# A change to a kernel

A Trainium2 kernel in raw Bass. Each change is traced through the code before it is run; then its result is given, and at the end why.

## The inputs

From the reference program:

~~~python
D_MODEL = 1024
BATCH = 1
SEQ = 256
DEPTH = 2
N_HEADS = 16
HEAD_DIM = D_MODEL // N_HEADS
N_KV_HEADS = 4
GROUP = N_HEADS // N_KV_HEADS
ROT_DIM = HEAD_DIM // 4
ROPE_THETA = 500000.0
WINDOW = 128
BLOCK = 128
CONV_WIDTH = D_MODEL
CONV_K = 3
D_FF = -(-8 * D_MODEL // (3 * 256)) * 256
Q_W = N_HEADS * HEAD_DIM
KV_W = N_KV_HEADS * HEAD_DIM
IN_COLS = Q_W + 2 * KV_W + 3 * CONV_WIDTH + 2 * D_MODEL
RMS_EPS = 1e-6
NEG_INF = -1e30
CHUNK = 64
N_A_LAYERS = DEPTH // 2
N_B_LAYERS = DEPTH - N_A_LAYERS
EPS = 1e-6
MA_HEADS = 8
MA_QK = 64
MA_V = D_MODEL // MA_HEADS
MA_CONV = 4
MA_QK_COLS = 2 * MA_HEADS * MA_QK
MA_PROJ = MA_QK_COLS + 2 * D_MODEL + 2 * MA_HEADS
SB_HEADS = 16
SB_DIM = D_MODEL // SB_HEADS
SB_BLOCK = 128
PEER_HEADS = 8
PEER_NKEYS = 128
PEER_EXPERTS = PEER_NKEYS * PEER_NKEYS
PEER_QDIM = 256
PEER_TOPK = 16
PEER_BLOCK = 128
_drawn_inputs = setup_inputs
def setup_inputs(seed=0):
    out = dict(first_inputs(seed))
    for name, value in second_inputs(seed + 1).items():
        if name != "x":
            out[name + "_2"] = value
    return out
def setup_inputs(seed=0):
    import zlib
    import numpy as np
    out = dict(_drawn_inputs(seed))
    spreads = {}
    factors = {'attn_sink': 8.0,
     'ada_b_2': 8.0,
     'norm_mix_g_2': 8.0,
     'norm_ffn_g_2': 8.0,
     'ma_hnorm_g_2': 8.0,
     'kv_ada_b_2': 8.0,
     'kv_norm_g_2': 8.0,
     'k_norm_g_2': 8.0,
     'sb_q_norm_g_2': 8.0}
    for name, (base, spread) in spreads.items():
        noise = np.random.default_rng([zlib.crc32(name.encode()), seed]).standard_normal(out[name].shape)
        drawn = base * np.exp(spread * noise) if base else spread * noise
        out[name] = __import__('jax').numpy.asarray(drawn.astype(out[name].dtype))
    for name, factor in factors.items():
        out[name] = (out[name] * factor).astype(out[name].dtype)
    return out
~~~

## The kernel

This version passes the check below. Parts that the changes do not touch are left out, as marked.

~~~python
import math
from contextlib import ExitStack
import numpy as np
import concourse.bass as bass
from concourse import mybir
F32 = mybir.dt.float32
F32R = mybir.dt.float32r
I32 = mybir.dt.int32
U32 = mybir.dt.uint32
ALU = mybir.AluOpType
ACT = mybir.ActivationFunctionType
AX = mybir.AxisListType
P = 128
D = 1024
SEQ = 256
NT = SEQ // P
KC = D // P
DEPTH = 2
# ... lines 19 to 25 left out
FC = D_FF // P
EPS = 1e-6
NEG = -1e30
R = 4
# ... lines 30 to 32 left out
CONVP_S, ATTNP_S, OUT_S, FFN_S, DOWN_S = 13, 15, 17, 19, 30
# ... lines 34 to 38 left out
D_UNITS = 4 + 4 + 4 + 4 + 4 + FC
A_UNITS = 4 + 2 + 4 + 6 + 4 + 4 + 4 + 4
G_PRE, G_FFN, CONVW = 0, KC, 2 * KC
NCOL = 2 * KC + 3 * KC
LSTM_HEADS, LSTM_QK, LSTM_V, LSTM_CONV = 8, 64, 128, 4
SB_HEADS, SB_DIM = 16, 64
PEER_HEADS, NKEYS, TOPK = 8, 128, 16
EXPERTS = NKEYS * NKEYS
ADA_CHUNKS = 2 * 6 * KC + 2 * KC
ADA_LAYER = ADA_CHUNKS // DEPTH
KV_ADA = 2 * 6 * KC
PICKS = PEER_HEADS * TOPK
RING = 8
HALF_RING = RING // 2
PART = 2
DIAGS = 8
CORE = 4
CHOICES = [[(0, 0, 2), (0, 2, 8)], [(0, 0, 8)], [(1, 0, 8)], [(1, 0, 8)]]
CHOICES_BEFORE = [0, 2, 3, 4, 5]
def counted(first, steps):
    out = []
    for name, n in steps:
# ... lines 61 to 72 stand in the diff
    return [(("core", i), CORE) for i in range(len(STICK_GROUPS[t]) + 2)]
def plan_of(t):
    out, q, step = ((3, 3, 4), (2, 2, 3))[t]
# ... lines 76 to 82 stand in the diff
N_MIX, N_FFN, N_KV, LCONV = 0, 2 * KC, 4 * KC, 5 * KC
NCOL2 = 5 * KC + LSTM_CONV * KC
# ... lines 85 to 95 stand in the diff
def build(nc, ins, out):
    ctx = ExitStack()
    with ctx:
        def sem(name):
            return ctx.enter_context(nc.semaphore(name))
        def psum(name):
            return ctx.enter_context(nc.psum_tensor(name, [P, 512], F32))
        def sb(name, shape, dt=F32, stack=ctx):
# ... lines 104 to 110 left out
        hT = sb("hT", [P, KC, SEQ])
        wring = sb("wring", [P, R, KC, COLS])
        adac = sb("adac", [P, ADA_CHUNKS])
        adal = sb("adal", [P, ADA_LAYER])
        cols2 = sb("cols2", [P, NCOL2])
        adab = sb("adab", [P, ADA_CHUNKS])
        rsb = sb("rsb", [P, 32])
        modA = sb("modA", [P, 5, KC])
# ... lines 119 to 127 left out
        def sa(name, shape, dt=F32):
# ... lines 129 to 137 left out
        def st(name, shape, dt=F32):
# ... lines 139 to 148 left out
        S = st("S", [P, 2, NT, SEQ])
# ... lines 150 to 168 left out
        grows = sb("grows", [P, 3, D])
        lstm = ExitStack()
        def sl(name, shape, dt=F32):
# ... lines 172 to 190 left out
        def se(name, shape, dt=F32):
# ... lines 192 to 205 left out
        eidx = se("eidx", [P, NT, PICKS], I32)
# ... lines 207 to 210 left out
        ring_a = wring[:, R2:R].rearrange("p r k n -> p (r k n)").rearrange("p (r d) -> p r d", d=2 * D)
        ring_b = se("ring_b", [P, HALF_RING, 2 * D])
# ... lines 213 to 219 stand in the diff
        early.close()
        qpt = cand[:, :, :].rearrange("p h (a n) -> p (h a) n", a=2)
        def sk(name, shape, dt=F32):
            return sb(name, shape, dt)
        after = sk("after", [P, P])
# ... lines 225 to 235 left out
        pd = [psum("pd0"), psum("pd1")]
# ... lines 237 to 239 left out
        w_in_slot = [sem(f"w_in_slot{i}") for i in range(R)]
        w_free = sem("w_free")
# ... lines 242 to 245 left out
        pd_full, pd_free = sem("pd_full"), sem("pd_free")
        pa_full, pa_free = sem("pa_full"), sem("pa_free")
# ... lines 248 to 254 stand in the diff
        nm_ready, p_ready = sem("nm_ready"), sem("p_ready")
        pt_full, pt_ready = sem("pt_full"), sem("pt_ready")
# ... lines 257 to 268 left out
        whi_ready, wlo_ready = sem("whi_ready"), sem("wlo_ready")
        even_half_used, down_half_used = sem("even_half_used"), sem("down_half_used")
# ... lines 271 to 276 stand in the diff
        v_ready = sem("v_ready")
        qk_pre, qk_silu = sem("qk_pre"), sem("qk_silu")
# ... lines 279 to 288 left out
        qp_ready, sc_ready, chosen = sem("qp_ready"), sem("sc_ready"), sem("chosen")
        g_arg, g_exp = sem("g_arg"), sem("g_exp")
        rows_free, wait_seen = sem("rows_free"), sem("wait_seen")
# ... lines 292 to 295 left out
        row_in = [sem(f"row_in{i}") for i in range(RING)]
# ... lines 297 to 312 left out
        def _(sp):
            for t in range(NT):
                sp.dma_start(x[:, t, :], ins["x"][0, t * P:(t + 1) * P, :]).then_inc(x_in, 16)
            sp.dma_start(ident[:, :], ins["c_ident"]).then_inc(ident_in, 16)
            def load(l, i, parts):
                sp.wait_ge(w_free, l * SLOTS_A + i + 1)
                for dst, src in parts:
                    sp.dma_start(dst, src).then_inc(w_in_slot[i % R], 16)
            def cut(w, l, c0, n, k0=0, k=KC):
                v = w[bass.ds(l, 1), k0 * P:(k0 + k) * P, c0:c0 + n]
                return v.rearrange("a (k p) n -> p (a k) n", p=P)
            def params(l):
                sp.wait_ge(cols_free, l + 1)
                sp.dma_start(cols[:, :], ins["cols_a"][bass.ds(l, 1)].rearrange("a p n -> p (a n)")).then_inc(cols_in, 16)
                sp.dma_start(sinks[:, :], ins["attn_sink"][bass.ds(l, 1), :].partition_broadcast(P).rearrange("p a h -> p (a h)")).then_inc(cols_in, 16)
            def gain(l, n):
                sp.wait_ge(gain_free[n], l + 1)
                sp.dma_start(post_gain[:, n, :], ins[("g_post_mix", "g_post_ffn")[n]][bass.ds(l, 1), :]
                             .partition_broadcast(P).rearrange("p a h -> p (a h)")).then_inc(gain_in[n], 16)
# ... lines 332 to 337 stand in the diff
                        params(l)
                    if i == 4:
                        for n in range(2):
                            gain(l, n)
                    if i < CONVP_S:
                        parts = [(slot(i), cut(ins["w_in"], l, i * COLS, COLS))]
# ... lines 344 to 346 left out
                    elif i < DOWN_S:
                        c0 = (i - FFN_S) * 256
# ... lines 349 to 354 left out
            def small_lstm():
                sp.wait_ge(x_ready, NT * (2 * DEPTH + 1))
                sp.dma_start(biglm[:, :], ins["c_biglm"]).then_inc(lstm_in, 16)
                sp.dma_start(wg[:, :, :], ins["ma_w_in_2"][0, :, 6 * COLS:6 * COLS + 16].rearrange("(k p) n -> p k n", p=P)).then_inc(lstm_in, 16)
                sp.dma_start(bif[:, :], ins["b_if"]).then_inc(lstm_in, 16)
                sp.dma_start(hng[:, :], ins["hnorm"]).then_inc(lstm_in, 16)
            def cols_of(name, n, l=0):
                w = ins[name]
# ... lines 363 to 373 stand in the diff
                sp.wait_ge(w_free, S2 + j + 1)
                sp.dma_start(slot(j), src).then_inc(w_in_slot[j % R], 16)
            sp.wait_ge(w_free, S2 + SLOTS_B + R)
            per_tile = (cols_of("kv_w_2", 4) + cols_of("sb_w_q_2", 2) + cols_of("sb_w_out_2", 2) + cols_of("peer_w_q_2", 4, 1))
            for m in range(NT * SLOTS_T):
                if m == R2:
                    sp.wait_ge(chosen, CHOICES_BEFORE[NT])
                    sp.dma_start(after[:, :], ins["c_after"]).then_inc(stick_in, 16)
                    sp.dma_start(tri[:, :], ins["c_tri"]).then_inc(stick_in, 16)
                    sp.dma_start(ones[:, :], ins["c_ones"]).then_inc(stick_in, 16)
                    sp.dma_start(qkg[:, 0, :], ins["k_norm_g_2"].rearrange("(a n) -> a n", a=1).partition_broadcast(P).rearrange("p a n -> p (a n)")).then_inc(stick_in, 16)
                    sp.dma_start(qkg[:, 1, :], ins["sb_q_norm_g_2"].partition_broadcast(P).rearrange("p a n -> p (a n)")).then_inc(stick_in, 16)
                    sp.dma_start(keysT[:, :, :], ins["keysT"][1]).then_inc(stick_in, 16)
                if m >= R2:
                    sp.wait_ge(w2_free, m - R2 + 1)
                sp.dma_start(wring[:, m % R2], per_tile[m % SLOTS_T]).then_inc(w2_in[m % R2], 16)
            for t in range(NT):
                sp.wait_ge(experts_done, NT + t + 1)
                sp.dma_start(out[0, t * P:(t + 1) * P, :], x[:, t, :]).then_inc(out_done, 16)
            sp.wait_ge(out_done, 16 * NT)
# ... lines 394 to 401 left out
        def _(pe):
            pe.sem_inc(w_free, R)
            pe.wait_ge(ident_in, 16)
            def transposes(u, base, src, dst_full):
                ring, full, free = base
                pe.wait_ge(free, u + 1)
                return [nc.tensor.transpose(ring[:, i * P:(i + 1) * P], src(i), ident[:, :]) for i in range(4)][-1].then_inc(full, 1)
            def weights(l, i):
                pe.wait_ge(w_in_slot[i % R], l * LANDED_LAYER[i % R] + landed(i))
            with pe.Fori(0, DEPTH) as l:
                nd, na, owed = [0], [0], [0]
                def used_up():
                    owed[0] += 1
                def mm(out_, lhsT, rhs, start, stop):
                    m = nc.tensor.matmul(out_, lhsT, rhs, start=start, stop=stop)
                    if owed[0] and not stop:
                        m.then_inc(w_free, 1)
                        owed[0] -= 1
                    return m
                def bank_d():
                    u = nd[0]
                    nd[0] += 1
                    pe.wait_ge(pd_free, l * D_UNITS + u + 1)
# ... lines 425 to 557 left out
                def split_row_outputs():
                    for n in range(FC, HALVES):
# ... lines 560 to 568 left out
                        for t in range(NT):
                            cut = slice(t * P, (t + 1) * P)
# ... lines 571 to 609 left out
            nd, na, owed = [DEPTH * D_UNITS], [DEPTH * A_UNITS], [0]
            def bank_d():
                u = nd[0]
                nd[0] += 1
                pe.wait_ge(pd_free, u + 1)
                return pd[u % 2]
            def bank_a():
                u = na[0]
                na[0] += 1
                pe.wait_ge(pa_free, u + 1)
                return pa[u % 2]
            def mm(out_, lhsT, rhs, start, stop):
                m = nc.tensor.matmul(out_, lhsT, rhs, start=start, stop=stop)
                if owed[0] and not stop:
                    m.then_inc(w_free, 1)
                    owed[0] -= 1
                return m
            def weights(j):
                pe.wait_ge(w_in_slot[j % R], DEPTH * LANDED_LAYER[j % R] + 16 * (j // R + 1))
# ... lines 629 to 648 left out
            def tile_columns(bank, full, src):
                for half in range(2):
                    b = bank()
                    for i in range(4):
                        c = 4 * half + i
                        m = nc.tensor.transpose(b[:, i * P:(i + 1) * P], src[:, c * P:(c + 1) * P], ident[:, :])
                    m.then_inc(full, 1)
            def gate_row(c0):
                for half in range(2):
                    b = bank_a()
                    for i in range(4):
                        c = c0 + 4 * half + i
# ... lines 661 to 676 stand in the diff
                        for k in range(KC):
# ... lines 678 to 686 stand in the diff
                row_unit(bank_d(), 7, 0, hT, pd_full, weights)
                pe.wait_ge(yT_ready, 2)
                row_unit(bank_d(), 6, 1, hT, pd_full)
                columns_of_tile(0)
                row_unit(bank_d(), 7, 1, hT, pd_full)
                pe.wait_ge(thT_ready, 1)
                queries(0, 0)
                rows_back(0)
                queries(0, 1)
                pe.wait_ge(experts_in, 32)
# ... lines 697 to 711 stand in the diff
                owed[0] = 0
                gate_row(8 * KC)
            def rows_back(t):
                for half in range(2):
                    b = bank_a()
                    for i in range(4):
                        m = nc.tensor.transpose(b[:, i * P:(i + 1) * P], hT[:, 4 * half + i, t * P:(t + 1) * P], ident[:, :])
                    m.then_inc(pa_full, 1)
            def key_bank(q, q4):
                b = bank_a()
                for i in range(4):
                    hp = 4 * q4 + i
                    m = nc.tensor.matmul(b[:, i * P:(i + 1) * P], q(hp), keysT[:, hp % 2, :], start=True, stop=True)
                m.then_inc(pa_full, 1)
            def key_scores(q):
                for q4 in range(4):
                    key_bank(q, q4)
            for t in range(NT):
# ... lines 730 to 735 stand in the diff
                col_unit(bank_d(), s // 2, s % 2, hT, pd_full)
            pe.wait_ge(lstm_in, 64)
            for g in range(2):
                for k in range(KC):
                    m = mm(pr[0][0:LSTM_HEADS, g * SEQ:(g + 1) * SEQ], wg[:, k, g * LSTM_HEADS:(g + 1) * LSTM_HEADS], hT[:, k, :],
# ... lines 741 to 747 left out
            for i in range(4):
                src = (gg, gm)[i // 2]
# ... lines 750 to 774 left out
            def gate_half(h):
# ... lines 776 to 779 left out
                for k in range(KC // 2 * (h % 2), KC // 2 * (h % 2 + 1)):
                    m = mm(gate_bank[-1][:, :], hT[:, k, t * P:(t + 1) * P], slot(j)[:, k, :], k == 0, k == KC - 1)
                if not first:
                    m.then_inc(pd_full, 1)
                    owed[0] += t
            for h in range(LSTM_HEADS + 1):
                if h < LSTM_HEADS:
                    lstm_scores(h)
# ... lines 788 to 794 stand in the diff
            multiplied_rows = [0]
            def weighted(tt, k, late=True):
                while multiplied_rows[0] < tt * PICKS + (multiplied(k) if late else k):
                    q = multiplied_rows[0]
                    multiplied_rows[0] += 1
                    if q % PICKS == 0 and tt:
                        pe.wait_ge(sums_read, tt)
                    pe.wait_ge(diag_ready, q + 1)
                    for half in range(2):
                        m = nc.tensor.matmul(pr[half][:, :], diag[:, q % DIAGS, :], row(q)[:, D + half * 512:D + (half + 1) * 512],
                                             start=(q % PICKS == 0), stop=(q % PICKS == PICKS - 1))
                    m.then_inc(rows_free, 1)
                if k == PICKS:
                    pe.drain().then_inc(sums_full, 1)
            def weights2(m):
                pe.wait_ge(w2_in[m % R2], 16 * (m // R2 + 1))
# ... lines 811 to 819 left out
            def second_layer(t):
                m0, cut = t * SLOTS_T, slice(t * P, (t + 1) * P)
# ... lines 822 to 827 left out
                for j in range(6):
                    src = hkT[:, :, :] if j < 4 else hT[:, :, cut]
# ... lines 830 to 916 left out
        def _(act):
# ... lines 918 to 929 left out
            with act.Fori(0, DEPTH) as l:
                na = [0]
                def take():
                    u = na[0]
                    na[0] += 1
                    act.wait_ge(pa_full, l * A_UNITS + u + 1)
                    return pa[u % 2][:, :]
                def row_squares(n):
                    nc.scalar.preload_act_table_set(ROOTS)
                    for k, (t, half) in enumerate(ROWS_BY[n]):
# ... lines 940 to 945 left out
                        else:
                            nc.scalar.activation(rsm[:, t:t + 1], ssm[:, t, 1:2], ACT.Abs_reciprocal_sqrt, bias=ms[:, t:t + 1],
                                                 scale=1.0 / D).then_inc(ssm_ready, 1)
# ... lines 949 to 962 left out
                for s in range(16):
                    i = CC_S + s // 2
                    j = s % 4
                    dst = {0: ccT, 2: sga, 3: sgb}.get(s // 4)
# ... lines 967 to 987 left out
                def upper_parts(h):
                    i = FFN_S + h // 2
                    if h % 2 == 0:
                        act.wait_ge(w_in_slot[i % R], l * LANDED_LAYER[i % R] + landed(i))
# ... lines 992 to 996 left out
                    nc.scalar.copy(whi[:, h % 2, ks, :], raw).then_inc(whi_ready, 1)
# ... lines 998 to 1002 left out
                for u in range(FC):
                    if u % 2 == 0:
                        upper_parts(u + 2)
                    act.wait_ge(pd_full, l * D_UNITS + 20 + u + 1)
                    act.wait_ge(silu_free, l * FC + u + 1)
                    nc.scalar.activation(silu[:, u % 2, :], pd[u % 2][:, 0:SEQ], ACT.Silu).then_inc(silu_ready, 1)
# ... lines 1009 to 1016 left out
            def take():
                u = na[0]
                na[0] += 1
                act.wait_ge(pa_full, u + 1)
                return pa[u % 2][:, :]
            def flat(v):
                return v.rearrange("p c n -> p (c n)")
            def experts_first():
# ... lines 1025 to 1027 left out
                def query(t, j):
                    nc.scalar.copy(flat(qp0[:, t, 4 * j:4 * j + 4, :]), take()).then_inc(pa_free, 1)
                    act.drain().then_inc(qp_ready, 1)
                def key(t, q4):
                    nc.scalar.copy(flat((sc, sc1)[t][:, 4 * q4:4 * q4 + 4, :]), take()).then_inc(pa_free, 1)
                    act.drain().then_inc(sc_ready, 1)
                query(0, 0)
                rows_back(0)
                query(0, 1)
# ... lines 1037 to 1054 stand in the diff
                if seeded:
                    act.drain()
                    nc.scalar.activation(rsx[:, t:t + 1], ssx[:, t:t + 1], ACT.Abs_reciprocal_sqrt, bias=EPS, scale=1.0 / D)
                act.drain().then_inc(tss_ready, 1)
            def rows_back(t):
                for half in range(2):
                    nc.scalar.copy(hrow[:, t, half * 512:(half + 1) * 512], take()).then_inc(pa_free, 1)
            def exponents(n, t, h0, h1):
                act.wait_ge(g_arg, n + 1)
                nc.scalar.activation(wexp[:, t, h0:h1], wexp[:, t, h0:h1], ACT.Exp).then_inc(g_exp, 1)
            gated = [0]
            def gelus(tt, k):
                while gated[0] < (tt * PICKS + k) // PART:
                    g = gated[0]
                    gated[0] += 1
                    p = g * PART % PICKS
                    act.wait_ge(dots_ready, g + 1)
                    nc.scalar.activation(gel[:, p:p + PART], dots[:, p:p + PART], ACT.Gelu)
                    act.drain()
                    for i in range(p, p + PART):
                        nc.scalar.activation(gel[:, i:i + 1], gel[:, i:i + 1], ACT.Copy,
                                             scale=wexp[:, g * PART // PICKS % NT, i // TOPK, i % TOPK:i % TOPK + 1])
                    act.drain()
                    for q in range(g * PART, (g + 1) * PART):
# ... lines 1079 to 1084 stand in the diff
            nc.scalar.activation(gl[:, :], ge[:, :], ACT.Ln, bias=1.0).then_inc(if_log, 1)
            def silu_columns(j):
                act.wait_ge(qk_pre, j + 1)
                nc.scalar.activation(qkT[:, 2 * j:2 * j + 2, :], qkT[:, 2 * j:2 * j + 2, :], ACT.Silu).then_inc(qk_silu, 1)
            def v_rows(j, t):
                nc.scalar.copy(vaug[:, t, 4 * j:4 * j + 4, 0:LSTM_V], take().rearrange("p (h v) -> p h v", v=LSTM_V)).then_inc(pa_free, 1)
# ... lines 1091 to 1100 left out
            nc.scalar.activation(gm[:, :], gm[:, :], ACT.Exp, scale=-1.0).then_inc(if_exp, 1)
            for h in range(LSTM_HEADS + 1):
                if h < LSTM_HEADS:
                    act.wait_ge(d_pre, h + 1)
                    nc.scalar.activation(Dt[:, h % 2, :], Dt[:, h % 2, :], ACT.Exp, scale=-1.0).then_inc(d_ready, 1)
                if h:
# ... lines 1107 to 1111 left out
                    m.then_inc(pa_free, 1)
                    act.drain()
                if h and h % 2 == 0:
                    u = DEPTH * D_UNITS + 8 + h // 2 - 1
                    j, t = (h // 2 - 1) // NT, (h // 2 - 1) % NT
                    act.wait_ge(pd_full, u + 1)
                    nc.scalar.copy(so[:, t, j * 512:(j + 1) * 512], pd[u % 2][:, :]).then_inc(pd_free, 1)
# ... lines 1119 to 1126 stand in the diff
                    b = take()
                    for i in range(4):
                        c = 4 * half + i
                        m = nc.scalar.activation(hT[:, c, t * P:(t + 1) * P], b[:, i * P:(i + 1) * P], ACT.Copy, scale=hng[:, c:c + 1])
                    m.then_inc(pa_free, 1)
                act.drain().then_inc(yT_ready, 1)
            experts_first()
            gelus(0, PLAN[0]["part", 7])
# ... lines 1135 to 1139 left out
            def second_layer(t):
                tile_squares(t, experts_done)
                cut = slice(t * P, (t + 1) * P)
                tt, at = 1 + t, PLAN[1 + t]
                gelus(tt, at["col1"])
                for n, dst in enumerate((krow[:, :], vrow[:, t], qrow[:, :])):
                    for j in range(2):
                        nc.scalar.copy(dst[:, j * 512:(j + 1) * 512], take()).then_inc(pa_free, 1)
# ... lines 1148 to 1150 left out
                for dst in (skT[:, :, cut], sqT(t)):
                    for half in range(2):
                        nc.scalar.copy(dst[:, 4 * half:4 * half + 4, :], take().rearrange("p (c n) -> p c n", n=P)).then_inc(pa_free, 1)
# ... lines 1154 to 1156 left out
                for i in range(len(groups) + 2):
                    gelus(tt, at["core", i])
                    nc.scalar.preload_act_table_set("natural_log_exp_and_others")
                    if i < len(groups):
# ... lines 1161 to 1167 left out
                        nc.scalar.activation(az[:, r, :], az[:, r, :], ACT.Ln, bias=1.0).then_inc(sL_ready, 1)
# ... lines 1169 to 1172 left out
                for half in range(2):
                    nc.scalar.copy(xn[:, t, half * 512:(half + 1) * 512], take()).then_inc(pa_free, 1)
                act.drain().then_inc(ty_rows, 1)
                gelus(tt, at["o"])
                for half in range(2):
                    nc.scalar.copy(hT[:, 4 * half:4 * half + 4, cut], take().rearrange("p (c n) -> p c n", n=P)).then_inc(pa_free, 1)
# ... lines 1179 to 1183 left out
                for j in range(4):
                    nc.scalar.copy(flat(qpt[:, 4 * j:4 * j + 4, :]), take()).then_inc(pa_free, 1)
                    gelus(tt, at["q", j])
                act.drain().then_inc(qp_ready, 1)
                for j in range(4):
                    nc.scalar.copy(flat(sc[:, 4 * j:4 * j + 4, :]), take()).then_inc(pa_free, 1)
# ... lines 1190 to 1198 left out
        def _(pool):
            pool.wait_ge(c_ready, 1)
            with pool.Fori(0, ADA_CHUNKS // 2) as i:
                for a in range(2):
                    pool.wait_ge(ada_free, 2 * i + a + 1)
                    pool.sem_inc(wait_seen, 1)
                    pool.dma_start(aring[:, a, :], ins["ada_rows"][bass.ds(2 * i + a, 1)].rearrange("a p n -> p (a n)")).then_inc(ada_in[a], 16)
# ... lines 1206 to 1221 stand in the diff
            dve.sem_inc(cols_free, 1)
            for n in range(2):
# ... lines 1224 to 1263 left out
            with dve.Fori(0, DEPTH) as l:
                nd = [0]
                nada = [0]
                def modulation(n):
                    for _ in range(n):
                        j = nada[0]
                        nada[0] += 1
                        dve.wait_ge(ada_in[j % 2], 16 * (ADA_LAYER // 2) * l + 16 * (j // 2) + 16)
                        nc.vector.tensor_tensor_reduce(out=aring[:, j % 2, :], in0=aring[:, j % 2, :], in1=crow[:, :], scale=1.0, scalar=0.0,
                                                       op0=ALU.mult, op1=ALU.add, accum_out=adal[:, j:j + 1]).then_inc(ada_free, 1)
                def take():
                    u = nd[0]
                    nd[0] += 1
                    dve.wait_ge(pd_full, l * D_UNITS + u + 1)
                    return pd[u % 2]
# ... lines 1279 to 1282 left out
                def norm(n, g):
                    normed_rows(2 * l + n)
                    for t in range(NT):
                        cut = slice(t * P, (t + 1) * P)
# ... lines 1287 to 1298 left out
                def add_rows(n):
                    dve.wait_ge(gain_in[n], 16 * l + 16)
                    for t in range(NT):
# ... lines 1302 to 1304 left out
                        for half in range(2):
                            cut = slice(half * 512, (half + 1) * 512)
# ... lines 1307 to 1402 left out
                for j in range(4):
# ... lines 1404 to 1407 left out
                    nc.vector.tensor_tensor(v, b[:, :], v, ALU.mult).then_inc(pd_free, 1)
# ... lines 1409 to 1411 left out
                for j in range(4):
# ... lines 1413 to 1415 left out
                    nc.vector.tensor_tensor(v, b[:, :], v, ALU.mult).then_inc(pd_free, 1)
# ... lines 1417 to 1425 left out
                for u in range(FC):
# ... lines 1427 to 1431 left out
                    nc.vector.tensor_tensor(f, b[:, SEQ:2 * SEQ], silu[:, u % 2, :], ALU.mult).then_inc(pd_free, 1)
# ... lines 1433 to 1438 left out
                        lower_parts(u + 2)
                    modulation(1)
# ... lines 1441 to 1449 stand in the diff
                u = nd[0]
# ... lines 1451 to 1458 stand in the diff
                return adac[:, c:c + KC]
            for n in range(5):
                c = KV_ADA + KC if n == 4 else ((n // 2) * 6 + 3 * (n % 2) + 1) * KC
                g = N_KV if n == 4 else (N_MIX, N_FFN)[n % 2] + (n // 2) * KC
                nc.vector.scalar_tensor_tensor(modA[:, n, :], adac[:, c:c + KC], 1.0, cols2[:, g:g + KC], ALU.add, ALU.mult)
            dve.drain()
            dve.sem_inc(mod_ready, 1)
            def norm(n, outs):
# ... lines 1467 to 1481 stand in the diff
                b = take()
                nc.vector.tensor_tensor(xn[:, t, c], b[:, :], grows[:, g, c], ALU.mult).then_inc(pd_free, 1)
            def gated_sum(t, done):
                dve.drain()
                nc.vector.tensor_tensor(x[:, t, :], x[:, t, :], xn[:, t, :], ALU.add).then_inc(done, 1)
# ... lines 1487 to 1500 left out
            def tile_modulated(outs, between=lambda n: None):
                for half in range(2):
                    b = take()
                    for m, dst in outs:
                        for i in range(4):
                            c = 4 * half + i
                            nc.vector.tensor_scalar(dst[:, c, :], b[:, i * P:(i + 1) * P], modA[:, m, c:c + 1], shift(m)[:, c:c + 1],
                                                    ALU.mult, ALU.add)
                    dve.drain()
                    dve.sem_inc(pd_free, 1)
                    between(2)
                dve.sem_inc(thT_ready, 1)
# ... lines 1513 to 1530 left out
            for j in range(KC // 2):
                b = take()
                nc.vector.tensor_copy(preT[:, 2 * j:2 * j + 2, LSTM_CONV - 1:], b[:, :].rearrange("p (c n) -> p c n", c=2)).then_inc(pd_free, 1)
# ... lines 1534 to 1541 left out
            for j in range(KC // 2):
                for k in range(LSTM_CONV):
                    for c in range(2):
                        cc = 2 * j + c
                        w = cols2[:, LCONV + LSTM_CONV * cc + k:LCONV + LSTM_CONV * cc + k + 1]
                        dst = qkT[:, cc, :] if k == LSTM_CONV - 1 else lcv[:, c, :]
# ... lines 1548 to 1612 left out
            tile_normed(0, 0, True)
            gated_half(1, 0, 0)
            tile_modulated([(1, hT[:, :, 0:P])])
# ... lines 1616 to 1622 stand in the diff
                dve.drain()
                spread()
                for i in heads:
                    nc.vector.max_index(idxs(i)[:, 0:8], vals(i)[:, 0:8], src(i))
                    nc.vector.match_replace(src(i), vals(i)[:, 0:8], src(i), -3e38)
# ... lines 1628 to 1637 left out
            def choose(n, t, spread=lambda: None):
# ... lines 1639 to 1678 left out
                nc.vector.tensor_reduce(wsum[:, h], wexp[:, t, h], AX.X, ALU.add)
                dve.drain()
                nc.vector.reciprocal(wsum[:, h], wsum[:, h])
                dve.drain()
                nc.vector.tensor_tensor(wexp[:, t, h], wexp[:, t, h], wsum[:, h].unsqueeze(2).to_broadcast([P, nh, TOPK]), ALU.mult)
# ... lines 1684 to 1690 stand in the diff
                    m.then_inc(dots_ready, 1)
            def picks(tt, k):
# ... lines 1693 to 1702 left out
            def finish(tt):
                t = tt % NT
                if tt + 1 < DEPTH * NT:
                    picks(tt + 1, PLAN[tt + 1]["first"])
                dve.wait_ge(sums_full, tt + 1)
                for half in range(2):
                    c = slice(half * 512, (half + 1) * 512)
                    nc.vector.tensor_tensor(xn[:, t, c], pr[half][:, :], grows[:, 1 + tt // NT, c], ALU.mult)
                dve.drain()
                dve.sem_inc(sums_read, 1)
                nc.vector.tensor_tensor(x[:, t, :], x[:, t, :], xn[:, t, :], ALU.add)
# ... lines 1714 to 1719 stand in the diff
            finish(0)
            def second_layer(t):
                tt, at = 1 + t, PLAN[1 + t]
                cut = slice(t * P, (t + 1) * P)
# ... lines 1724 to 1813 left out
def kernel(**inputs):
# ... lines 1815 to 1831 left out
    arrays, ins = {}, {}
    for name, v in sent.items():
        arrays[f"in_{name}"] = np.ascontiguousarray(v)
        ins[name] = nc.dram_tensor(f"in_{name}", v.shape, mybir.dt.from_np(v.dtype), kind="ExternalInput").ap()
# ... lines 1836 to 1838 left out
~~~

## The check

Each version is built for the chip and then run in the instruction-level simulator with its race detector on. The run must end, and the outputs must be finite and agree with the reference within bounds. A version can fail by a data race, a semaphore race, a deadlock, NaN or inf, wrong values, a read of memory that it has not written, or a refusal by the build. The simulator fills memory that was never written with NaN and refuses most reads of bytes that still belong to an earlier tile. The race detector takes semaphore waits and drains, with what follows from them, as order. Queue order serves between TensorE's matmuls and transposes, except in the row-tile case below; on another engine it does not order a compute instruction's write after an earlier compute instruction's read, whatever the distance. It also counts as data races, when nothing orders them, two engines on one PSUM bank and 32-partition quadrant, reads included; two matmuls from different row tiles of one tiling mode into one bank and quadrant; and two Pool instructions in which different Q7 cores both read or both write the same 16 partitions, the cores being counted from each operand's start partition. A wait on an engine's compute instruction covers its earlier compute instructions. Most reads of SBUF or PSUM bytes last written under another tensor's name are refused, padding included.

## Change 1, to the kernel above

~~~diff
--- before.py
+++ after.py
@@ -61,12 +61,6 @@
         first += n
         out.append((name, first))
     return dict(out)
-def entry(q):
-    return q % HALF_RING if q < RING else q % RING
-def ring_use(q):
-    return sum(entry(i) == entry(q) for i in range(q + 1))
-def ring_last(q):
-    return max([i for i in range(max(0, q - RING), q) if entry(i) == entry(q)], default=-1)
 def choice(name, n):
     return [((name, i), n) for i in range(11)]
 def groups_of(t):
@@ -76,7 +70,7 @@
     return counted(0, [("first", 2), ("norm", 2), ("cols", 4), ("col0", 2), ("col1", 2)] + [(("in", j), 3) for j in range(6)]
                    + [("heads", 2)] + groups_of(t) + [("o", 2), ("out0", out), ("out1", out), ("fnorm", 2), ("fcols", 2), ("fcol0", 1), ("fcol1", 1)]
                    + [(("q", j), q) for j in range(4)] + [("keys", 2)] + choice("choose", step))
-EARLY = (0, 2, 4, 6)
+ORDER_1, EARLY = (2, 3, 0, 1), (0, 2, 4, 8)
 def multiplied(k):
     return k if k == PICKS else max(0, (k - 1) // PART * PART)
 S2 = DEPTH * SLOTS_A
@@ -85,11 +79,11 @@
 PEER_A_UNITS = 4 + 8 + 8 + 2
 LSTM_A_UNITS = 6 + 4 + LSTM_HEADS + 4
 TILE_A_UNITS = 10 + 2 + 2 + 2 + 4 + 4
-SLOTS_B, R2, SLOTS_T = 16, 2, 12
+SLOTS_B, KEPT, R2, SLOTS_T = 14, 12, 2, 12
 STICK_GROUPS = [[[h + p + 2 * i for i in range(4)] for h in (0, 8) for p in range(2)],
                 [[h + p + 2 * i for i in range(2)] for h in (0, 4, 8, 12) for p in range(2)]]
 STICK_BEFORE = [0, len(STICK_GROUPS[0])]
-PLAN = [counted(0, [(("part", i), n) for i, n in enumerate((0, 2, 2, 2, 2, 2, 2, 3, 3, 3, 3))] + choice("choose", 4)),
+PLAN = [counted(0, [(("part", i), n) for i, n in enumerate((2, 2, 2, 2, 2, 2, 2, 2, 3, 3, 3))] + choice("choose", 4)),
         plan_of(0), plan_of(1), {"first": 2}]
 assert max(max(p.values()) for p in PLAN) <= PICKS
 STICK_FULL = [DEPTH * A_UNITS + LSTM_A_UNITS + PEER_A_UNITS + TILE_A_UNITS * t + 11 for t in range(NT)]
@@ -213,7 +207,7 @@
         diag = junk[:, :].rearrange("p (r n) -> p r n", n=P)
         assert DIAGS * P == D
         def row(q):
-            return (ring_b, ring_a)[entry(q) // HALF_RING][:, entry(q) % HALF_RING, :]
+            return (ring_b, ring_a)[q % RING // HALF_RING][:, q % HALF_RING, :]
         early = ExitStack()
         qp0 = sb("qp0", [P, NT, 2 * PEER_HEADS, P], F32, early)
         sc1 = sb("sc1", [P, 2 * PEER_HEADS, NKEYS], F32, early)
@@ -248,7 +242,7 @@
         x_ready = sem("x_ready")
         ss_ready = sem("ss_ready")
         xn_ready = sem("xn_ready")
-        hT_ready = sem("hT_ready")
+        hT_ready, hT_upper = sem("hT_ready"), sem("hT_upper")
         rope_done = sem("rope_done")
         qk_ready = sem("qk_ready")
         sc_full, sc_seen, sc_read = sem("sc_full"), sem("sc_seen"), sem("sc_read")
@@ -271,6 +265,7 @@
         out_done = sem("out_done")
         c_in, c_ready = sem("c_in"), sem("c_ready")
         ada_in, ada_free, ada_ready = [sem("ada_in0"), sem("ada_in1")], sem("ada_free"), sem("ada_ready")
+        adab_in = sem("adab_in")
         cols2_in, lstm_in, stick_in, experts_in = sem("cols2_in"), sem("lstm_in"), sem("stick_in"), sem("experts_in")
         mod_ready = sem("mod_ready")
         grows_ready = sem("grows_ready")
@@ -332,6 +327,7 @@
             sp.dma_start(crow[:, :], ins["c_2"].partition_broadcast(P).rearrange("p a n -> p (a n)")).then_inc(c_in, 16)
             sp.dma_start(mask8[:, :, :], ins["c_mask8"]).then_inc(const_in, 16)
             sp.dma_start(cs[:, :, :, :], ins["c_cs"]).then_inc(const_in, 16)
+            sp.dma_start(adab[:, :], ins["ada_bias"]).then_inc(adab_in, 16)
             with sp.Fori(0, DEPTH) as l:
                 for i in range(SLOTS_A):
                     if i == 0:
@@ -363,11 +359,10 @@
                 w = w[l] if len(w.shape) == 3 else w
                 return [w[:, c * COLS:(c + 1) * COLS].rearrange("(k p) n -> p k n", p=P) for c in range(n)]
             sp.dma_start(cols2[:, :], ins["cols_b"]).then_inc(cols2_in, 16)
-            sp.dma_start(adab[:, :], ins["ada_bias"]).then_inc(cols2_in, 16)
-            for j, src in enumerate(cols_of("ma_w_in_2", 6) + cols_of("ma_w_out_2", 2) + 2 * cols_of("peer_w_q_2", 4)):
+            for j, src in enumerate(cols_of("ma_w_in_2", 6) + cols_of("ma_w_out_2", 2) + cols_of("peer_w_q_2", 4) + cols_of("peer_w_q_2", 2)):
                 if j == R:
                     small_lstm()
-                if j == SLOTS_B - 4:
+                if j == KEPT - 1:
                     sp.wait_ge(mixed, 1)
                     sp.dma_start(keysT[:, :, :], ins["keysT"][0]).then_inc(experts_in, 16)
                     sp.dma_start(iota[:, :], ins["c_iota"]).then_inc(experts_in, 16)
@@ -661,16 +656,12 @@
                         m = nc.tensor.matmul(b[:, i * P:(i + 1) * P], adac[:, c:c + 1].to_broadcast([P, P]), ident[:, :],
                                              start=True, stop=True)
                     m.then_inc(pa_full, 1)
-            def gate_rows():
-                pe.wait_ge(mod_ready, 1)
-                for c0 in (2 * KC, 5 * KC, 11 * KC):
-                    gate_row(c0)
             def experts_first():
                 def columns_of_tile(t):
                     pe.wait_ge(txn_ready, t + 1)
                     tile_columns(bank_d, pd_full, xn[:, t])
                 def queries(t, j):
-                    m = NT * 4 + t * 4 + j
+                    m = NT * 4 + j + (4 if t and j < 2 else 0)
                     weights(m)
                     b = bank_a()
                     for c in range(4):
@@ -678,9 +669,9 @@
                             i = mm(b[:, c * P:(c + 1) * P], slot(m)[:, k, c * P:(c + 1) * P], hT[:, k, t * P:(t + 1) * P],
                                    k == 0, k == KC - 1)
                     i.then_inc(pa_full, 1)
-                    owed[0] += 1
+                    owed[0] += 1 if t or j < 2 else 0
                 def keys(t, q4):
-                    pe.wait_ge(qp_ready, 4 * t + q4 + 1)
+                    pe.wait_ge(qp_ready, 4 * t + (4 if t else q4 + 1))
                     key_bank(lambda hp: qp0[:, t, hp, :], q4)
                 pe.wait_ge(yT_ready, 1)
                 row_unit(bank_d(), 6, 0, hT, pd_full, weights)
@@ -697,15 +688,17 @@
                 keys(0, 0)
                 queries(0, 2)
                 keys(0, 1)
+                queries(0, 3)
                 columns_of_tile(1)
-                queries(0, 3)
                 keys(0, 2)
+                for c0 in (5 * KC, 11 * KC):
+                    gate_row(c0)
+                keys(0, 3)
                 pe.wait_ge(thT_ready, 2)
                 rows_back(1)
-                keys(0, 3)
-                for j in range(4):
+                for j, k in zip(ORDER_1, EARLY):
                     queries(1, j)
-                    weighted(0, EARLY[j], False)
+                    weighted(0, k, False)
                 for q4 in range(4):
                     keys(1, q4)
                 pe.drain().then_inc(w_free, 1)
@@ -730,6 +723,7 @@
                 pe.wait_ge(xn_ready, NT * 2 * DEPTH + t + 1)
                 tile_columns(bank_d, pd_full, xn[:, t])
             pe.wait_ge(hT_ready, NT * (2 * DEPTH + 1))
+            pe.wait_ge(hT_upper, NT)
             for s in range(4):
                 if s % 2 == 0:
                     weights(s // 2)
@@ -788,7 +782,7 @@
                 if h:
                     gate_half(h - 1)
                     lstm_values(h - 1)
-            gate_rows()
+            gate_row(2 * KC)
             for t in range(NT):
                 pe.wait_ge(y_rows, t + 1)
                 tile_columns(bank_a, pa_full, xn[:, t])
@@ -1037,18 +1031,22 @@
                 key(0, 0)
                 query(0, 2)
                 key(0, 1)
+                exponents(0, 0, *CHOICES[0][0][1:])
                 query(0, 3)
                 key(0, 2)
+                for g in (1, 2):
+                    gate_rows(g)
+                key(0, 3)
                 rows_back(1)
-                key(0, 3)
-                exponents(0, 0, *CHOICES[0][0][1:])
-                for j in range(4):
+                for j, k in zip(ORDER_1, EARLY):
                     query(1, j)
-                    gelus(0, EARLY[j])
+                    gelus(0, k)
                 for q4 in range(4):
                     key(1, q4)
+                gate_rows(0)
+            def gate_rows(g):
                 for half in range(2):
-                    nc.scalar.copy(grows[:, 0, half * 512:(half + 1) * 512], take()).then_inc(pa_free, 1)
+                    nc.scalar.copy(grows[:, g, half * 512:(half + 1) * 512], take()).then_inc(pa_free, 1)
             def tile_squares(t, done, seeded=False):
                 act.wait_ge(done, t + 1)
                 nc.scalar.activation(xn[:, t, :], x[:, t, :], ACT.Square, accum_out=ssx[:, t:t + 1])
@@ -1079,6 +1077,16 @@
                         if q >= DIAGS:
                             act.wait_ge(rows_free, q - DIAGS + 1)
                         nc.scalar.activation(diag[:, q % DIAGS, :], ident[:, :], ACT.Copy, scale=gel[:, q % PICKS:q % PICKS + 1]).then_inc(diag_ready, 1)
+            act.wait_ge(mod_ready, 1)
+            for t in range(NT):
+                u = DEPTH * D_UNITS + 2 * t + 1
+                act.wait_ge(pd_full, u + 1)
+                for i in range(4):
+                    c = 4 + i
+                    m = nc.scalar.activation(hT[:, c, t * P:(t + 1) * P], pd[u % 2][:, i * P:(i + 1) * P], ACT.Identity,
+                                             scale=modA[:, 0, c:c + 1], bias=adac[:, c:c + 1])
+                m.then_inc(pd_free, 1)
+                act.drain().then_inc(hT_upper, 1)
             act.wait_ge(if_abs, 1)
             nc.scalar.activation(ge[:, :], ge[:, :], ACT.Exp, scale=-1.0)
             act.drain()
@@ -1119,8 +1127,7 @@
             act.drain().then_inc(num_ready, 1)
             for t in range(NT):
                 nc.scalar.activation(so[:, t, :], so[:, t, :], ACT.Sigmoid).then_inc(so_ready, 1)
-            for half in range(6):
-                nc.scalar.copy(grows[:, half // 2, (half % 2) * 512:(half % 2 + 1) * 512], take()).then_inc(pa_free, 1)
+            gate_rows(0)
             act.drain().then_inc(grows_ready, 1)
             for t in range(NT):
                 for half in range(2):
@@ -1206,16 +1213,16 @@
             for tt in range(DEPTH * NT):
                 for p in range(PICKS):
                     q = tt * PICKS + p
-                    if q == RING + HALF_RING:
-                        pool.wait_ge(w_free, S2 + SLOTS_B + R)
+                    if q == HALF_RING:
+                        pool.wait_ge(w_free, S2 + KEPT + R)
                     for i, (_, h0, _) in enumerate(CHOICES[tt]):
                         if p == h0 * TOPK:
                             pool.wait_ge(chosen, CHOICES_BEFORE[tt] + i + 1)
-                    if q >= HALF_RING and ring_last(q) >= 0:
-                        pool.wait_ge(rows_free, ring_last(q) + 1)
+                    if q >= RING:
+                        pool.wait_ge(rows_free, q - RING + 1)
                     pool.sem_inc(wait_seen, 1)
                     pool.indirect_dma_start(out=row(q), out_offset=None, in_=ins["peer_uv"],
-                                            in_offset=bass.IndirectOffsetOnAxis(ap=eidx[:, tt % NT, p:p + 1], axis=0)).then_inc(row_in[entry(q)], 16)
+                                            in_offset=bass.IndirectOffsetOnAxis(ap=eidx[:, tt % NT, p:p + 1], axis=0)).then_inc(row_in[q % RING], 16)
         @block.vector
         def _(dve):
             dve.sem_inc(pd_free, 2)
@@ -1441,9 +1448,9 @@
                 for h in range(FC + 2, HALVES):
                     lower_parts(h)
                     modulation(1)
+                dve.wait_ge(adab_in, 16)
+                nc.vector.tensor_tensor(adac[:, bass.ds(l * ADA_LAYER, ADA_LAYER)], adal[:, :], adab[:, bass.ds(l * ADA_LAYER, ADA_LAYER)], ALU.add)
                 add_rows(1)
-                nc.vector.tensor_copy(adac[:, bass.ds(l * ADA_LAYER, ADA_LAYER)], adal[:, :])
-                dve.drain()
                 assert (nd[0], nada[0]) == (D_UNITS, ADA_LAYER)
             nd = [DEPTH * D_UNITS]
             def take():
@@ -1451,8 +1458,7 @@
                 nd[0] += 1
                 dve.wait_ge(pd_full, u + 1)
                 return pd[u % 2]
-            dve.wait_ge(cols2_in, 32)
-            nc.vector.tensor_tensor(adac[:, :], adac[:, :], adab[:, :], ALU.add)
+            dve.wait_ge(cols2_in, 16)
             dve.drain()
             def shift(n):
                 c = KV_ADA if n == 4 else ((n // 2) * 6 + 3 * (n % 2)) * KC
@@ -1467,15 +1473,14 @@
                 normed_rows(2 * DEPTH + n)
                 for t in range(NT):
                     cut = slice(t * P, (t + 1) * P)
-                    for j in range(2):
-                        b = take()
-                        for m, dst in outs:
-                            for i in range(4):
-                                c = 4 * j + i
-                                nc.vector.tensor_scalar(dst[:, c, cut], b[:, i * P:(i + 1) * P], modA[:, m, c:c + 1], shift(m)[:, c:c + 1],
-                                                        ALU.mult, ALU.add)
-                        dve.drain()
-                        dve.sem_inc(pd_free, 1)
+                    b = take()
+                    nd[0] += 1
+                    for m, dst in outs:
+                        for c in range(4):
+                            nc.vector.tensor_scalar(dst[:, c, cut], b[:, c * P:(c + 1) * P], modA[:, m, c:c + 1], shift(m)[:, c:c + 1],
+                                                    ALU.mult, ALU.add)
+                    dve.drain()
+                    dve.sem_inc(pd_free, 1)
                     dve.sem_inc(hT_ready, 1)
             def gated_half(t, g, half):
                 c = slice(half * 512, (half + 1) * 512)
@@ -1616,7 +1621,6 @@
             gated_half(1, 0, 1)
             gated_sum(1, mixed)
             tile_normed(1, 1, True)
-            tile_modulated([(1, hT[:, :, P:SEQ])])
             def top16(src, vals, idxs, heads, spread):
                 for i in heads:
                     nc.vector.max(vals(i)[:, 0:8], src(i))
@@ -1684,7 +1688,7 @@
                 dve.drain()
             dotted = [0]
             def dot(q):
-                dve.wait_ge(row_in[entry(q)], 16 * ring_use(q))
+                dve.wait_ge(row_in[q % RING], 16 * (q // RING + 1))
                 m = nc.vector.tensor_tensor_reduce(out=row(q)[:, 0:D], in0=row(q)[:, 0:D], in1=hrow[:, q // PICKS % NT, :], scale=1.0,
                                                    scalar=0.0, op0=ALU.mult, op1=ALU.add, accum_out=dots[:, q % PICKS:q % PICKS + 1])
                 if q % PART == PART - 1:
@@ -1714,6 +1718,7 @@
                 dve.drain()
                 dve.sem_inc(experts_done, 1)
             choose(0, 0)
+            tile_modulated([(1, hT[:, :, P:SEQ])])
             choose(1, 0, spread_over(0, "part"))
             choose(2, 1, spread_over(0, "choose"))
             picks(0, PICKS)
~~~

### Trace

1. Diff by hunk.
 - `entry`, `ring_use`, `ring_last` are removed; `ORDER_1` is added and `EARLY` becomes (0,2,4,8).
 - `SLOTS_B` goes from 16 to 14 and `KEPT` = 12. `PLAN[0]` parts now start at 2.
 - `row(q)` uses q % 8.
 - New semaphores: `hT_upper`, `adab_in`.
 - SP: `adab` loads early, 14 weight slots are used, and the keysT load sits at j=11.
 - PE: gate rows are spread out, `queries` gets a new index and owed rule, `keys(1,·)` waits differ, `hT_upper` is waited for.
 - ACT: it follows the new order and evacuates the odd `pd` bank of each tile into `hT`.
 - Pool: waits for q==4 and q>=8.
 - DVE: the adab add moves into the loop before `add_rows(1)`, `norm` takes only even banks, and `tile_modulated` of tile 1 moves behind `choose(0,0)`.

2. Weight slots. Peer weights are j=8..11 in slots 0..3, then j=12,13 in slots 0,1. `m = NT * 4 + j + (4 if t and j < 2 else 0)` gives 8,9,10,11 for tile 0. In `ORDER_1` it gives 10,11,12,13 for tile 1, which are columns 2,3,0,1, so the data match. Owed frees are 8,9 in tile 0 and 10,11,12,13 in tile 1, the last by `pe.drain().then_inc(w_free, 1)`. That is 8+6 = 14 = `SLOTS_B`. Load 12 waits for slot 8's free, which is posted at the first matmul of `queries(0,1)`. Load 13 waits for slot 9's, posted in `queries(0,2)`. No cycle appears.

3. Ring. Rows 4..7 lie in `wring` slots 2,3. Pool waits for `S2 + KEPT + R`, meaning 12 slots freed. Slot 11's free is on the first matmul of `queries(1,0)`, behind `queries(1,3)`, and matmuls complete in program order. `weighted(0,8)` comes after `queries(1,1)`, so rows 4..7 can arrive by then. Row 8 waits for rows_free 1, row 9 for 2, row 255 for 248. `row_in` expects 16*(q//8+1): 16 at q=7, 32 at q=8. These agree.

4. keysT at j=11. The previous load on SP (j=10) waited for `S2+11`, so slot 6 was free. `row_unit(..., 6, 1, ...)` follows `pe.wait_ge(yT_ready, 2)`, so ACT's reads of `hng` are over. The exact aliasing is left out, and no conflict is visible.

5. ACT and PE on bank_a. PE: q00, back0 (2), q01, k00, q02, k01, q03, k02, gates (4), k03, back1 (2), q12, q13, q10, q11, four keys, gate (2). ACT takes the same list, with `gate_rows(1)`, `(2)` at the four and `gate_rows(0)` last. Chunks 5*KC and 11*KC land in grows 1 and 2 as before. LSTM loses 4 units and PEER gains 4, so `STICK_FULL`, which uses the sum, holds. `exponents(0, ...)` now precedes `key(0,2)`. Whether `choose(0,0)` asks only for the first key bank is in left-out lines.

6. PE's removed `pe.wait_ge(mod_ready, 1)`: does `gate_row(2 * KC)` still follow the adac write? PE earlier waits for hT_ready, incremented by DVE after its drain and after `mod_ready`. It closes on `pe.wait_ge(hT_ready, NT * (2 * DEPTH + 1))`.

7. The adab add. Its neighbours on DVE, in order, are:
 `modulation(1)`, ending in `accum_out=adal[:, j:j + 1]).then_inc(ada_free, 1)`;
 `dve.wait_ge(adab_in, 16)`;
 `nc.vector.tensor_tensor(adac[...], adal[:, :], adab[...], ALU.add)`.
 What orders the last accumulator write before this read of all of `adal`? At l=0 the wait is met by SP's DMA of `adab`, issued before SP's layer loop, which says nothing about DVE. At l=1 it is met already. `modulation` is printed whole and has no drain. Chunk j's `ada_in` wait can imply that the reduction which freed its buffer, j-2, is complete. So column ADA_LAYER-1, and probably the one before, has no such witness. Any wait inside `lower_parts(h)` comes before the last `modulation(1)`.
 The older text had `add_rows(1)` between the reduction and the copy; the move took that away. The Trainium skill's Vector engine page says the pipeline flush does not make a same-engine read-after-write safe, and that a small statistic read by the next op came back stale. This is an unordered write and read of SBUF, met at the end of layer 0 on every schedule.

8. Other ends of that move. `adac` is written before `add_rows(1)` and read after the `dve.drain()` that follows `cols2_in`, so that end is ordered. `adab` is loaded under its own name before use. `cols2_in` now receives one 16, and its wait is 16.

9. Split evacuation of `pd`. With N = DEPTH * D_UNITS, tile 0 uses N (bank 0, DVE) and N+1 (bank 1, ACT). PE's tile 1 takes N+2 into bank 0 and waits for pd_free >= N+3. The count stands at N+2 (initial 2 plus N frees), so one more increment suffices. DVE's `dve.sem_inc(pd_free, 1)` for bank 0 or ACT's `m.then_inc(pd_free, 1)` for bank 1 can supply it.
 Does another wait pin DVE's? `xn_ready` for tile 1 relates to `normed_rows`, which runs before the tile loop, so it does not. If ACT is first, PE transposes into bank 0 while DVE reads it. This is a second fault: a wait that different increments can meet, with a bank conflict behind it. It is met after both layers.

10. ACT's operands: `Identity` with scale `modA[:, 0, c]` and bias `adac[:, c]` equals DVE's multiply and add, since shift(0) starts at column 0. `act.wait_ge(mod_ready, 1)` orders both. The drain before `hT_upper` and PE's wait for `NT` close the hT side.

11. Weighing. Slot, ring and bank_a counts hold. Two faults remain. The unordered read of `adal` right behind its last accumulator write comes first in the run and depends on no timing. The shared `pd_free` count comes later and would show as a semaphore race. The forecast is a data race on `adal`, with the semaphore race as the next likeliest.

Verdict before the run: it fails with a data race (chance of passing: 8 in 100).

### Result

The version failed with a data race.

~~~text
RaceCondition: Single-core race (core 0)
READ(adal) without proper synchronization with prior op WRITE(adal) which is DVE instruction #430, but this READ is only synchronized with DVE instructions through #428.
Prior Instruction I-13687 : DVE TENSOR_TENSOR_REDUCE wait:S[ada_in0]>=R[DVE_tmp_13684] out=[dt.float32@aring_set:[[2048, 128], [1, 1024]], dt.float32@adal_set+54:[[56, 128], [1, 1]]] in=[dt.float32@aring_set:[[2048, 128], [1, 1024]], dt.float32@crow_set:[[1024, 128], [1, 1024]], 0, 1] isa_opcode=174 verify=True op_name=TENSOR_TENSOR_REDUCE rd1_en=True subdim=0 shape=CustomDveShape.TTSS imm2=0.0 row=1 perf_max=0 stateful=False 
Current Instruction I-13695 : DVE TensorTensor out=[dt.float32@adac_set:R[DVE_tmp_13702][[112, 128], [1, 56]]] in=[dt.float32@adal_set:[[56, 128], [1, 56]], dt.float32@adab_set:R[DVE_tmp_13700][[112, 128], [1, 56]]] op=AluOpType.add 
~~~

## Trying a fix

Step 7 found this fault. DVE instruction #430 is its last `modulation(1)` reduction, writing column 54 of `adal`'s 56-column row; the moved add is I-13695, ordered only through #428. A drain must precede the add. Step 9's separate `pd_free` ambiguity is closed in the same patch.

~~~diff
--- before.py
+++ after.py
@@ -722,4 +722,6 @@
             for t in range(NT):
                 pe.wait_ge(xn_ready, NT * 2 * DEPTH + t + 1)
+                if t:
+                    pe.wait_ge(hT_upper, t)
                 tile_columns(bank_d, pd_full, xn[:, t])
             pe.wait_ge(hT_ready, NT * (2 * DEPTH + 1))
@@ -1086,6 +1088,8 @@
                     m = nc.scalar.activation(hT[:, c, t * P:(t + 1) * P], pd[u % 2][:, i * P:(i + 1) * P], ACT.Identity,
                                              scale=modA[:, 0, c:c + 1], bias=adac[:, c:c + 1])
-                m.then_inc(pd_free, 1)
-                act.drain().then_inc(hT_upper, 1)
+                act.drain()
+                act.wait_ge(hT_ready, NT * 2 * DEPTH + t + 1)
+                act.sem_inc(pd_free, 1)
+                act.sem_inc(hT_upper, 1)
             act.wait_ge(if_abs, 1)
             nc.scalar.activation(ge[:, :], ge[:, :], ACT.Exp, scale=-1.0)
@@ -1450,4 +1454,5 @@
                     modulation(1)
                 dve.wait_ge(adab_in, 16)
+                dve.drain()
                 nc.vector.tensor_tensor(adac[:, bass.ds(l * ADA_LAYER, ADA_LAYER)], adal[:, :], adab[:, bass.ds(l * ADA_LAYER, ADA_LAYER)], ALU.add)
                 add_rows(1)
~~~

The drain completes every `adal` write before the add. `hT_ready` puts ACT's `pd_free` increment behind DVE's for each tile, and `hT_upper` holds tile 1's transposes behind both, so the increments have one order; their counts stay the same. The copies may still overlap. No wait cycle appears. The next layer's `adal` writes likely follow a drain in `add_rows` or `norm`, whose lines are left out. Passing is likelier than not. Chance of passing: 74 in 100.

The patched version passed the check.

The pass supports the drain as the cure of the `adal` fault; the patched version was not run on a chip. One reading in the cause is wrong: "its last `modulation(1)` reduction" writes column 55, and column 54 is the one before. Nor must it be a drain that precedes the add: a wait for the count that the last reduction posts on `ada_free` would also order it, though that was not run. The two `pd_free` hunks were not tested alone. They give up the overlap of tile 1's first transposes with ACT's bank 1 copy. The forecast guessed, as it said, at the drains left out.

## Why change 1 failed

The deciding rule comes from the check: on DVE, waits and drains make order, and the detector did not take queue order for this read after the writes. SP issues the DMA of `adab` before its layer loop, behind none of the reductions, so the wait for it orders nothing between them and the add. In the passing kernel `add_rows(1)` stood between the reductions and the copy; its waits or drains, partly left out, likely protected the read.

On a chip: the Trainium skill's Vector engine page says the pipeline flush does not make a same-engine read-after-write safe, but one intervening op removed the measured staleness. Column 54 has a later reduction behind it; column 55 is read last of 56. Real stale data is possible but not settled, and not run.

The trace in hindsight. The trace's forecast of a data race on `adal` was right, and step 7 decided it. Step 7's placing of the fault at the end of layer 0 is likely; the message does not name the layer.

These hold on a recount: 14 frees in step 2, Pool's wait at 12 slots and the rows_free waits of 1 and 248 in step 3, and the `pd_free` arithmetic of step 9, with N = 84.

Step 9's second fault was not reached in the failing run. The patched version does not have it: ACT's increment follows DVE's through `hT_ready`, and tile 1's transposes follow both through `hT_upper`. That the check would have reported it is likely, not run.

Steps 4 and 5 rest partly on left-out lines, as they say.

To carry over. When an operation on the Vector engine is moved up behind the last writers of what it reads, check which wait or drain covers the last of those writes; a wait on an unrelated DMA does not.
